# A change to a kernel

A Trainium2 kernel in raw Bass. Each change is traced through the code before it is run; then its result is given, and at the end why.

## The inputs

From the reference program:

~~~python
D_MODEL = 1024
BATCH = 1
SEQ = 256
DEPTH = 4
HEAD_DIM = 64
ROT_DIM = HEAD_DIM // 4
ROPE_THETA = 500000.0
N_MIXERS = 3
A_HEADS = D_MODEL // HEAD_DIM
A_KV_HEADS = 4
A_WINDOW = 128
WIN_BLK = 128
B_HEADS = D_MODEL // HEAD_DIM
B_GROUPS = ((128, 1), (512, 4), (2048, 16))
C_HEADS = D_MODEL // HEAD_DIM
MOBA_BLOCK = 256
MOBA_TOPK = 3
MOBA_QCHUNK = 16
D_FF = ((8 * D_MODEL + 3 * 256 - 1) // (3 * 256)) * 256
DN_ALPHA = (2 * DEPTH) ** 0.25
DN_BETA = (8 * DEPTH) ** -0.25
LN_EPS = 1e-5
NEG = -1e30
DEPTH_2 = 2
EPS = 1e-6
GM_WIDTH = 512
GM_GROUPS = 4
GM_GROUP_DIM = GM_WIDTH // GM_GROUPS
GM_CHUNK = 128
SSM_INNER = 1024
SSM_HEAD_DIM = 64
SSM_HEADS = SSM_INNER // SSM_HEAD_DIM
SSM_GROUPS = 2
SSM_STATE = 128
SSM_CONV = 4
SSM_CONV_DIM = SSM_INNER + 2 * SSM_GROUPS * SSM_STATE
SSM_CHUNK = 128
DA_HEADS = 4
DA_HEAD_DIM = 64
DA_V_DIM = 2 * DA_HEAD_DIM
DA_QK_WIDTH = DA_HEADS * 2 * DA_HEAD_DIM
DA_WIDTH = DA_HEADS * DA_V_DIM
ROPE_DIM = DA_HEAD_DIM // 4
def setup_inputs(seed=0):
    out = dict(first_inputs(seed))
    for name, value in second_inputs(seed + 1).items():
        if name != "x":
            out[name + "_2"] = value
    return out
def setup_inputs(seed=0):
    import zlib
    import numpy as np
    out = dict(_drawn_inputs(seed))
    spreads = {}
    factors = {'a_sinks': 5.842,
     'gm_v_norm_g_2': 3.828,
     'ssm_conv_b_2': 3.022,
     'da_q_norm_g_2': 3.16,
     'da_k_norm_g_2': 2.812,
     'ffn_conv_b_2': 3.193,
     'a_b_qkv': 3.241,
     'ssm_d_2': 2.752}
    for name, (base, spread) in spreads.items():
        noise = np.random.default_rng([zlib.crc32(name.encode()), seed]).standard_normal(out[name].shape)
        drawn = base * np.exp(spread * noise) if base else spread * noise
        out[name] = jnp.asarray(drawn.astype(out[name].dtype))
    for name, factor in factors.items():
        out[name] = (out[name] * factor).astype(out[name].dtype)
    return out
~~~

## The kernel

This version passes the check below. Parts that the changes do not touch are left out, as marked.

~~~python
import math
from collections import Counter
from contextlib import ExitStack
import numpy as np
import concourse.bass as bass
from concourse import mybir
F32 = mybir.dt.float32
F32R = mybir.dt.float32r
I32 = mybir.dt.int32
ALU = mybir.AluOpType
ACT = mybir.ActivationFunctionType
AX = mybir.AxisListType
# ... lines 13 to 70 left out
def stream_plan():
# ... lines 72 to 90 left out
            rows("b_w_o", 0, range(4))
        else:
            for hh in range(2):
                for part in range(3):
                    cols("c_w_qkv", 0, [part * 1024 + hh * 512])
            rows("c_w_o", 0, range(4))
        for n in range(NFF + 2):
            if n < NFF:
                cols("w_gate_up", i, [256 * n, FF + 256 * n])
            if n >= 2:
                rows("w_down", i, [n - 2])
    for l in range(2):
        cols("w_in_2", l, [512])
        for n in range(3):
            cols("w_in_2", l, [2048 + 512 * n])
        for s in (0, 1024, 1536, 4624, 3600, 4112):
            cols("w_in_2", l, [s])
        for b, br in enumerate("abc"):
            if b == 2:
                for d in range(2):
                    cols("w_in_2", l, [5136 + 1024 * b + 512 * d])
            for d in range(2):
                if b < 2:
                    cols("w_in_2", l, [5136 + 1024 * b + 512 * d])
                cols(f"w_branch_{br}_2", l, [512 * d], halves=(0, 1) if br == "b" else (0,))
        rows("w_out_2", l, range(4))
        for n in range(NFF + 2):
            if n < NFF:
                cols("ffn_w_up_2", l, [256 * n, FF + 256 * n])
            if n >= 2:
# ... lines 121 to 127 stand in the diff
PAIRS = ((0, 1), (2, 3))
UPS = ((4, 5), (6, 7))
class Order:
    def __init__(self):
        self.steps = []
        self.uses = Counter()
        self.use = {}
        self.count = Counter()
        self.mark = {}
        self.gone = {}
# ... lines 138 to 144 stand in the diff
        self.side, self.pre, self.late = [], [], []
        self.ring = 0
        self.groups = 0
        self.units = 0
    def step(self, *what):
        self.steps.append(what)
    def counts(self, sem, key, by=1):
        self.count[sem] += by
        self.mark[sem, key] = self.count[sem]
    def bank(self, key, b):
        self.use[key] = (b, self.uses[b])
        self.uses[b] += 1
    def aux(self, key):
        self.bank(key, RING[self.ring % 3])
        self.ring += 1
    def load_next(self):
        if self.loaded < NT:
            self.step("load", self.loaded)
            self.loaded += 1
    def halve_next(self):
        if self.halved < NT:
            self.step("hi", self.halved)
            self.lows.append(self.halved)
            self.halved += 1
    def low_now(self, on="V"):
        i = self.lows.pop(0)
# ... lines 171 to 177 stand in the diff
        self.used += 1
        while self.halved <= i:
            self.halve_next()
        while self.lows and self.lows[0] <= i:
            self.low_now()
        return i
    def gone_by_count(self, i):
        self.counts("gone", i)
        self.gone[i] = ("gone", self.mark["gone", i])
    def gone_by_bank(self, i, key):
        b, n = self.use[key]
# ... lines 189 to 196 stand in the diff
    def pump(self, n=1):
        if self.lows and not self.late and not self.closing:
            self.lowtick += 1
# ... lines 200 to 205 stand in the diff
            while self.side and next(self.side[0], "end") == "end":
                self.side.pop(0)
    def drive(self, gen, n=1):
        for _ in gen:
            self.pump(n)
    def drain(self):
        self.flush()
        while self.side:
            self.pump()
    def run(self, gen):
        for _ in gen:
            pass
    def tok_out(self, g, name, layer, c0, x, first=False, banks=None, then=None):
        c0 = c0 if isinstance(c0, tuple) else (c0,)
        banks = banks or PAIRS[self.groups % 2]
        self.groups += 1
        for t in range(2):
            self.bank(("tok", g, t), banks[t])
        held = {}
        for half, t in ((0, 0), (1, 0), (0, 1), (1, 1)) if first else ((0, 0), (0, 1), (1, 0), (1, 1)):
            if half not in held:
                held[half] = self.tile(("c", name, layer, c0, half))
            for k in (0, 2):
                done = half == t == 1 and k == 2
                self.step("tok", g, half, t, k, held[half], x)
                if done:
                    self.gone_by_bank(held[half], ("tok", g, 1))
                elif t and k == 2:
                    self.gone_by_count(held[half])
                if then and half == 1 and k == 2:
                    then(t)
                if first and half == 1 and t == k == 0:
                    while self.late:
                        self.late.pop(0)()
# ... lines 240 to 243 left out
        banks = banks or PAIRS[self.groups % 2]
        self.groups += 1
        for i in range(2):
            self.bank(("col", g, i), banks[i])
        for half, key in enumerate(keys):
            w = self.tile(key)
            last = half == len(keys) - 1
            for i in range(2):
                for s in range(2):
                    self.step("col", g, half, i, s, w, src, pairs[i][s], last)
                    if i and s:
                        if last:
                            self.gone_by_bank(w, ("col", g, 1))
                        else:
                            self.gone_by_count(w)
                    yield
            self.let_go(w)
    def row_acc(self, name, layer, blks, a, src, first, boundary=None, last_ready=None):
        held = [self.tile(("k", name, layer, blk)) for blk in blks]
        if first:
            for t in range(2):
                for c in range(2):
                    self.bank(("acc", a, t, c), 2 * t + c)
        if boundary is None:
            for n, w in enumerate(held):
                for t in range(2):
                    for k in range(2):
                        self.step("row", a, blks[n], t, k, w, src, first and n == 0 and k == 0, t == k == 1)
                        if t and k:
                            self.gone_by_count(w)
                        yield
# ... lines 275 to 281 stand in the diff
        self.closing = True
        for t in range(2):
            for n, w in enumerate(held[:-1]):
                for k in range(2):
                    self.step("row", a, blks[n], t, k, w, src, first and n == 0 and k == 0, t == k == 1)
                if t:
                    self.gone_by_count(w)
                    self.let_go(w)
                yield
            if last_ready and not t:
                yield from last_ready()
            if t:
                while self.lows:
                    self.low_now("G")
                between()
            for c in range(2):
                self.step("close", a, blks[-1], t, c, held[-1], src)
                if t and c:
                    self.gone_by_bank(held[-1], ("acc", a, 1, 1))
                    self.let_go(held[-1])
                closed(t, c)
                if t == 0:
                    yield
        self.closing = False
    def boundary(self, a, warm=True):
        later = []
        def parts(t):
            for q in range(2):
                self.bank(("turned", a + 1, t, q), 4 + 2 * t + q)
                self.counts("xf", (a + 1, t, q))
                self.counts("xhi", (a + 1, t, q))
# ... lines 313 to 350 left out
        def second():
            parts(1)
            while later:
                low()
        def finish():
            while later:
# ... lines 357 to 362 left out
            if a < 11:
                self.late.append(second)
# ... lines 365 to 369 left out
    def attention(self, a, n, mask, ready, consume, kidx, dv, sinks=None, tail=None, pace=7):
        due = []
        for v in range(n + 2):
            if v % 4 == 0 and v < n:
                while not ready(a + v // 4):
# ... lines 375 to 429 left out
    def project(self, name, layer, i, ready, boundary_of):
        a = 2 * i
        for blk in range(2):
            while blk not in ready:
                self.pump()
            self.drive(self.row_acc(name, layer, (blk,), a, "o", blk == 0), 6)
        while 2 not in ready:
            self.pump()
        end, finish = boundary_of(a, False)
        def last_ready():
            while 3 not in ready:
# ... lines 441 to 494 left out
    def mixer_bc(self, i):
# ... lines 496 to 498 left out
        for hh in range(2):
            for g in range(ng):
# ... lines 501 to 518 left out
                def heads(u=u, hh=hh, g=g, done=done):
                    while len(done) < 2:
# ... lines 521 to 540 left out
    def ffn(self, f, up, down, layer):
        a = 2 * f + 1
        acts = self.gated if f < 4 else self.convolved
        def middle(n, raw):
            if raw:
# ... lines 546 to 618 left out
    def mixer_2(self, l):
# ... lines 620 to 761 left out
        for p, part in enumerate("qk"):
            plain((part, u), 3600 + 512 * p, 2)
            while "xn" not in seen:
# ... lines 765 to 790 left out
        def attn():
            while len(done) < 2:
# ... lines 793 to 821 left out
        while "y" not in seen:
# ... lines 823 to 850 left out
    def beginning(self):
        self.step("begin")
        for _ in range(NRAW):
            self.load_next()
        self.halve_next()
# ... lines 856 to 861 left out
        self.halve_next()
# ... lines 863 to 882 left out
    def build(self):
# ... lines 884 to 896 left out
        assert self.used == NT and not self.late and not self.side and not self.pre
# ... lines 898 to 901 left out
        self.engine, self.sem, self.own = engine, sem, own
        self.n = 0
        self.seen = Counter()
    def wait_ge(self, name, value):
        if self.seen[name] < value:
            self.seen[name] = value
            self.engine.wait_ge(self.sem[name], value)
# ... lines 909 to 912 left out
def low_sem(o, i):
    return "lo" + o.low_on[i]
# ... lines 915 to 920 left out
def tensor_program(pe, o, B, sem):
    p = Lane(pe, sem, None)
    use, mark = o.use, o.mark
# ... lines 924 to 926 left out
    def weight_ready(w):
        p.wait_ge(low_sem(o, w), mark[low_sem(o, w), w])
# ... lines 929 to 945 left out
    def tok(g, half, t, k0, w, x):
# ... lines 947 to 960 left out
        elif k0 and t:
            last.then_inc(sem["gone"], 1)
# ... lines 963 to 978 left out
    def col(g, half, i, s, w, src, block, final):
# ... lines 980 to 996 left out
        elif s and i:
            last.then_inc(sem["gone"], 1)
# ... lines 999 to 1013 left out
    def row(a, blk, t, k, w, src, first, gone):
# ... lines 1015 to 1025 left out
        if gone:
            last.then_inc(sem["gone"], 1)
# ... lines 1028 to 1236 left out
    def yparts(l, t, q):
        b, n = use["yturn", l, t, q]
        p.wait_ge("yn", mark["yn", (l, t)])
        p.wait_ge(f"empty{b}", n)
        for k in range(4):
            kk = 4 * q + k
            last = tr(B.bank[b][:, 128 * k:128 * k + 128], B.y[:, t, 128 * kk:128 * kk + 128])
        last.then_inc(sem[f"full{b}"], 1)
    does = {"turn_x": turn_x, "tok": tok, "col": col, "row": row, "close": close, "parts": parts, "turn": turn,
            "score": score, "probs": probs, "pv": pv, "opart": opart, "turned_up": turned_up, "dt": dt, "dt_turn": dt_turn, "xs": xs,
            "ends": ends, "cb": cb, "state": state, "off": off, "decay": decay, "diag": diag, "mix": mix,
            "yparts": yparts}
    for what, *args in o.steps:
        if what in does:
            does[what](*args)
def scalar_program(ac, o, B, sem, ins):
    a = Lane(ac, sem, "own_a")
    use, mark = o.use, o.mark
    def act(out, i, f, bias=0.0, scale=1.0, acc=None):
        if acc is None:
            return ac.activation(out, i, f, bias=bias, scale=scale)
        return ac.activation(out, i, f, bias=bias, scale=scale, accum_out=acc)
    def copy(out, i):
        return ac.activation(out, i, ACT.Copy)
    def begin():
        ac.dma_start(B.cst[:, :], ins["consts"]).then_inc(sem["const"], 16)
        ac.dma_start(B.col[:, :], ins["cols"]).then_inc(sem["cols"], 16)
        ac.dma_start(B.posi[:, :], ins["positions"]).then_inc(sem["pos"], 16)
    def hi(i):
        s, r = i % NHL, i % NRAW
# ... lines 1267 to 1273 stand in the diff
        copy(B.act(0)[0][:, 4 * q:4 * q + 4, 128 * t:128 * t + 128],
             B.bank[b][:, :].rearrange("p (k n) -> p k n", k=4)).then_inc(sem["xhi"], 1)
    def angles():
        a.wait_ge("stat_v", mark["stat_v", "angle"])
        act(B.cc[:, :, :], B.ang[:, :, 0:16], ACT.Sin)
        act(B.ss[:, :, :], B.ang[:, :, 16:32], ACT.Sin).then_inc(sem["stat_a"], 1)
    def load_ab(i):
        ac.dma_start(B.abq[:, :], bcast(row(ins, f"abqkv{i // 3}"))).then_inc(sem["ab"], 16)
        ac.dma_start(B.sink[:, :], bcast(row(ins, "sinks"))).then_inc(sem["ab"], 16)
    def load_abo(j):
        if j:
            ac.dma_start(B.abo[:, :], bcast(row(ins, "abo1"))).then_inc(sem["abo"], 16)
    def warm(a_):
        a.wait_ge("eps", 2)
        act(B.st[:, 0, 30:31], B.eps[:, 0:1], ACT.Sqrt)
    def norm(a_, t):
        s = B.st[:, t, :]
        b, n = use["acc", a_, t, 1]
        a.wait_ge("stat_v", mark["stat_v", ("variance", a_, t)])
        act(s[:, 14:15], s[:, 13:14], ACT.Sqrt, bias=B.eps[:, 0:1]).then_inc(sem["stat_a"], 1)
        a.wait_ge("stat_v", mark["stat_v", ("shift", a_, t)])
        act(B.xn[:, t, 512:1024], B.bank[b][:, :], ACT.Identity, scale=s[:, 16:17],
            bias=s[:, 15:16]).then_inc(sem[f"empty{b}"], 1)
    def affine(a_, t):
        for h in range(2):
            c = slice(512 * h, 512 * h + 512)
            a.wait_ge("stat_v", mark["stat_v", ("affine", a_, t, h)])
            act(B.xn[:, t, c], B.x[:, t, c], ACT.Square, acc=B.st[:, t, 17 + h:18 + h]).then_inc(sem["stat_a"], 1)
    def square(a_, t, c):
        b, n = use["acc", a_, t, c]
# ... lines 1304 to 1312 left out
    def parts(x, t, q):
        b, n = use["turned", x, t, q]
        a.wait_ge("xf", mark["xf", (x, t, q)])
        copy(B.act(x)[0][:, 4 * q:4 * q + 4, 128 * t:128 * t + 128],
             B.bank[b][:, :].rearrange("p (k n) -> p k n", k=4)).then_inc(sem["xhi"], 1)
    def qk_in(part, u):
# ... lines 1319 to 1325 left out
        for t in range(2):
            b, n = use["tok", (part, u), t]
            a.wait_ge(f"full{b}", n + 1)
            copy(B.buf[part][:, t, :], B.bank[b][:, :]).then_inc(sem[f"empty{b}"], 1)
    def v_in(u):
        for t in range(2):
            b, n = use["tok", ("v", u), t]
            a.wait_ge(f"full{b}", n + 1)
            copy(B.v[B.slot(u)][:, t, :], B.bank[b][:, :]).then_inc(sem[f"empty{b}"], 1)
    def turn(key, t, buf, dst):
        b, n = use["turn", key, t]
        to = (B.qT if dst[0] == "q" else B.kT)[B.slot(dst[1])]
        a.wait_ge(f"full{b}", n + 1)
        copy(to[:, :, 128 * t:128 * t + 128],
# ... lines 1340 to 1351 left out
    def probs(first, v):
        b, n = use["T", first, v + 1, 0]
        a.wait_ge(f"full{b}", n + 1)
        copy(B.PT[0][:, 0:384], B.bank[b][:, 0:384]).then_inc(sem[o.copied[first, v, 0][0]], 1)
# ... lines 1356 to 1360 left out
    def opart(key, source):
# ... lines 1362 to 1364 left out
        copy(B.oh[:, 2 * blk:2 * blk + 2, :],
             B.bank[b][:, :].rearrange("p (k n) -> p k n", k=2)).then_inc(sem["ohi"], 1)
    def unturned(f):
        for t in range(2):
            b, n = use["tok", ("up", f), t]
            a.wait_ge(f"full{b}", n + 1)
            copy(B.PT[t][:, :], B.bank[b][:, :]).then_inc(sem[f"empty{b}"], 1)
# ... lines 1372 to 1379 left out
    def hhi(f, n, s):
# ... lines 1381 to 1385 left out
        copy(B.hh[n % 3][:, s, :], B.hf[:, s, :]).then_inc(sem["hhi"], 1)
# ... lines 1387 to 1393 left out
        for j, to in enumerate((B.sg, B.hf)):
# ... lines 1395 to 1411 left out
    def setup(l):
# ... lines 1413 to 1416 left out
        copy(B.wdh[:, :], B.colp(f"wdt{l}")).then_inc(sem["wdh"], 1)
# ... lines 1418 to 1440 left out
    def dt(l, x):
        b, n = use["dt", l]
        a.wait_ge(f"full{b}", n + 1)
        copy(B.dtT[:, :], B.bank[b][0:16, 0:256]).then_inc(sem[f"empty{b}"], 1)
# ... lines 1445 to 1449 left out
    def xs(l, t, q):
        b, n = use["xs", l, t, q]
        a.wait_ge(f"full{b}", n + 1)
        copy(B.xs[:, t, 512 * q:512 * q + 512], B.bank[b][:, :]).then_inc(sem[f"empty{b}"], 1)
    def ends(l):
# ... lines 1455 to 1458 left out
        copy(B.btok[:, :, :], B.bank[b][:, 128:384].rearrange("p (a b) -> p a b", a=2)).then_inc(sem[f"empty{b}"], 1)
    def state(l, g):
        b, n = use["state", l, g]
        a.wait_ge(f"full{b}", n + 1)
        copy(B.xn[:, 1, 512 * g:512 * g + 512], B.bank[b][:, :]).then_inc(sem[f"empty{b}"], 1)
# ... lines 1464 to 1475 left out
    def ya_hi(l, j):
        a.wait_ge("yam", mark["yam", (l, j)])
        copy(B.oh[:, 2 * j:2 * j + 2, :], B.sigs[0][:, 2 * j:2 * j + 2, :]).then_inc(sem["yahi"], 1)
# ... lines 1479 to 1509 left out
    def yparts(l, t, q):
# ... lines 1511 to 1519 left out
        for k in range(4):
            kk = 4 * q + k
            last = act(f[:, 128 * k:128 * k + 128], B.bank[b][:, 128 * k:128 * k + 128], ACT.Identity,
                       scale=g[:, kk:kk + 1])
        last.then_inc(sem[f"empty{b}"], 1)
        a.wait_ge(f"empty{b}", n + 1)
        copy(B.oh[:, 4 * q:4 * q + 4, 128 * t:128 * t + 128],
             f.rearrange("p (k n) -> p k n", k=4)).then_inc(sem["yhi"], 1)
    def mparts(l, j):
        d = j // 2
        b, n = use["col", ("gate", l, 2, 1), 1]
        a.wait_ge(f"full{b}", n + 1)
        a.wait_ge("mgv", mark["mgv", (l, d, j % 2)])
        copy(B.act(8)[0][:, 2 * j:2 * j + 2, :], B.merged[:, 2 * j:2 * j + 2, :]).then_inc(sem["mhi"], 1)
    does = {"begin": begin, "hi": hi, "turn_x": turn_x, "angles": angles, "load_ab": load_ab, "load_abo": load_abo,
            "warm": warm, "norm": norm, "affine": affine, "square": square, "rms": rms, "parts": parts,
            "qk_in": qk_in, "v_in": v_in, "turn": turn, "exp": exp, "probs": probs, "merge": merge,
            "opart": opart, "unturned": unturned, "silu": silu, "hhi": hhi, "tap": tap, "silu2": silu2,
            "gelu_v": gelu_v, "gm_squares": gm_squares, "setup": setup, "tap_b": tap_b, "silu_b": silu_b,
            "dt": dt, "softplus": softplus, "xs": xs, "ends": ends, "state": state, "decay": decay, "gelu_u": gelu_u,
            "ya_hi": ya_hi, "z": z, "head_roots": head_roots, "rms_y": rms_y, "sigmoid": sigmoid,
            "yparts": yparts, "mparts": mparts}
    for what, *args in o.steps:
        if what in does:
            does[what](*args)
def vector_program(ve, o, B, sem):
    v = Lane(ve, sem, "own_v")
    use, mark = o.use, o.mark
    def begin():
        ve.memset(B.eps[:, 0:1], LN_EPS).then_inc(sem["eps"], 1)
        ve.memset(B.eps[:, 1:2], RMS_EPS).then_inc(sem["eps"], 1)
# ... lines 1551 to 1557 stand in the diff
        xh, xl = B.act(0)
        v.wait_ge("xhi", mark["xhi", (0, t, q)])
        ve.tensor_tensor(xl[:, 4 * q:4 * q + 4, sl], B.bank[b][:, :].rearrange("p (k n) -> p k n", k=4),
                         xh[:, 4 * q:4 * q + 4, sl], ALU.subtract).then_inc(sem[f"empty{b}"], 1)
    def parts(x, t, q):
        b, n = use["turned", x, t, q]
        bk = B.bank[b]
        if x < 8:
            i, j = divmod(x - 1, 2)
            g, bias = B.colp(f"g{i}{j}"), B.colp(f"b{i}{j}")
        else:
            g, bias = B.colp(("ang0", "fng0", "ang1", "fng1")[x - 8]), None
        v.wait_ge("cols", 16)
        v.wait_ge(f"full{b}", n + 1)
        for k in range(4):
            kk, cs = 4 * q + k, slice(128 * k, 128 * k + 128)
            if bias is None:
                last = ve.tensor_scalar(bk[:, cs], bk[:, cs], g[:, kk:kk + 1], None, ALU.mult)
            else:
                last = ve.tensor_scalar(bk[:, cs], bk[:, cs], g[:, kk:kk + 1], bias[:, kk:kk + 1], ALU.mult, ALU.add)
        last.then_inc(sem["xf"], 1)
    def xlo(x, t, q):
        b, n = use["turned", x, t, q]
        sl = slice(128 * t, 128 * t + 128)
        xh, xl = B.act(x)
        v.wait_ge("xhi", mark["xhi", (x, t, q)])
        ve.tensor_tensor(xl[:, 4 * q:4 * q + 4, sl], B.bank[b][:, :].rearrange("p (k n) -> p k n", k=4),
                         xh[:, 4 * q:4 * q + 4, sl], ALU.subtract).then_inc(sem[f"empty{b}"], 1)
    def angles():
        ang, kf, ki = B.ang, B.kf, B.ki
# ... lines 1588 to 1633 left out
        B.stat_i = v.mine(ve.bn_stats(B.st[:, t, 6 * c:6 * c + 6], B.bank[b][:, :]))
# ... lines 1635 to 1737 left out
    def heads(a, pair, hh):
# ... lines 1739 to 1744 left out
        for i in range(2):
            c = 128 * p + 64 * i
            src, gone = values(a, pair, i)
            r = B.rl[:, s, 2 * i:2 * i + 2].unsqueeze(2).broadcast_to([128, 2, 64])
            ve.tensor_tensor(B.og[hh][:, :, c:c + 64], src, r, ALU.mult).then_inc(sem[gone], 1)
    def merge(u, p, g):
        c = slice(4 * p, 4 * p + 4)
        values(u, p, 1)
        if g == 0:
            for i in range(2):
                src, gone = values(u, p, i)
                ve.tensor_copy(B.og[0][:, :, 128 * p + 64 * i:128 * p + 64 * i + 64], src).then_inc(sem[gone], 1)
# ... lines 1757 to 1764 left out
        ve.tensor_tensor(e[:, 0, :], run_m, m0, ALU.subtract)
        ve.tensor_tensor(e[:, 1, :], run_m, m, ALU.subtract).then_inc(sem["stat_v"], 1)
# ... lines 1767 to 1779 left out
        for i in range(2):
            h = 128 * p + 64 * i
            src, gone = values(u, p, i)
            ve.tensor_tensor(B.og[g][:, :, h:h + 64], src,
                             e[:, 1, 2 * i:2 * i + 2].unsqueeze(2).broadcast_to([128, 2, 64]),
                             ALU.mult).then_inc(sem[gone], 1)
# ... lines 1786 to 1789 left out
        to = B.og[0][:, :, 128 * p:128 * p + 128]
        ve.tensor_tensor(to, to, B.og[g][:, :, 128 * p:128 * p + 128], ALU.add).then_inc(sem["merged"], 1)
    def opart(key, source):
# ... lines 1793 to 1795 left out
        ve.tensor_tensor(B.ol[:, 2 * blk:2 * blk + 2, :], B.bank[b][:, :].rearrange("p (k n) -> p k n", k=2),
                         B.oh[:, 2 * blk:2 * blk + 2, :], ALU.subtract).then_inc(sem[f"empty{b}"], 1)
# ... lines 1798 to 1805 left out
    def hlo(f, n, s):
        v.wait_ge("hhi", mark["hhi", (f, n, s)])
        ve.tensor_tensor(B.hl[n % 3][:, s, :], B.hf[:, s, :], B.hh[n % 3][:, s, :],
                         ALU.subtract).then_inc(sem["hlo"], 1)
# ... lines 1810 to 1823 left out
        for j, to in enumerate((B.sg, B.hf)):
# ... lines 1825 to 1852 left out
    def setup(l):
        lam_init = 0.8 - 0.6 * math.exp(-0.3 * l)
        v.wait_ge("wdh", mark["wdh", l])
        ve.tensor_tensor(B.wdl[:, :], B.colp(f"wdt{l}"), B.wdh[:, :], ALU.subtract).then_inc(sem["wdl"], 1)
# ... lines 1857 to 1864 left out
        i = v.mine(ve.tensor_tensor(B.lamt[:, 4:5], B.lamt[:, 2:3], B.lamt[:, 3:4], ALU.subtract))
# ... lines 1866 to 1868 left out
        B.am_i = v.mine(ve.tensor_scalar(B.am[:, :], B.am[:, :], -1.0, None, ALU.mult))
# ... lines 1870 to 1880 left out
    def softplus(l):
# ... lines 1882 to 1897 left out
        ve.tensor_tensor(q, ea, q, ALU.subtract).then_inc(sem["stat_v"], 1)
# ... lines 1899 to 1902 left out
        ve.scalar_tensor_tensor(out=dt, in0=dt, scalar=0.0, in1=ea, op0=ALU.max,
                                op1=ALU.add).then_inc(sem["dtv"], 1)
# ... lines 1905 to 1956 left out
    def ya_lo(l, j):
        sl = slice(2 * j, 2 * j + 2)
        v.wait_ge("yahi", mark["yahi", (l, j)])
        ve.tensor_tensor(B.ol[:, sl, :], B.sigs[0][:, sl, :], B.oh[:, sl, :], ALU.subtract).then_inc(sem["yalo"], 1)
# ... lines 1961 to 1981 left out
    def differ(u, g, l):
# ... lines 1983 to 1994 left out
        for t in range(2):
# ... lines 1996 to 2001 left out
            ve.scalar_tensor_tensor(out=to, in0=B.bank[b][:, 384:512], scalar=B.rl[:, s, t:t + 1], in1=to,
                                    op0=ALU.mult, op1=ALU.subtract).then_inc(sem[f"empty{b}"], 1)
    def yparts(l, t, q):
        sl = slice(128 * t, 128 * t + 128)
        v.wait_ge("yhi", mark["yhi", (l, t, q)])
        ve.tensor_tensor(B.ol[:, 4 * q:4 * q + 4, sl], B.full[:, q, :].rearrange("p (k n) -> p k n", k=4),
                         B.oh[:, 4 * q:4 * q + 4, sl], ALU.subtract).then_inc(sem["ylo"], 1)
# ... lines 2009 to 2014 left out
            b3 = B.bank[b][:, :].rearrange("p (s n) -> p s n", s=2)
            v.wait_ge(f"full{b}", n + 1)
            v.wait_ge(f"empty{bg}", ng + 1)
            if b_ == 0:
                ve.tensor_tensor(out, b3, s3, ALU.mult).then_inc(sem[f"empty{b}"], 1)
                continue
            ve.tensor_tensor(s3, b3, s3, ALU.mult).then_inc(sem[f"empty{b}"], 1)
            if b_ == 2:
                v.wait_ge(f"empty{b}", n + 1)
                v.wait_ge("mgg", mark["mgg", (l, d, j)])
                ve.tensor_tensor(out, out, s3, ALU.add).then_inc(sem["mgv"], 1)
    def mparts(l, j):
        sl = slice(2 * j, 2 * j + 2)
        xh, xl = B.act(8)
        v.wait_ge("mhi", mark["mhi", (l, j)])
        ve.tensor_tensor(xl[:, sl, :], B.merged[:, sl, :], xh[:, sl, :], ALU.subtract).then_inc(sem["mlo"], 1)
    does = {"begin": begin, "loV": lo, "turn_x": turn_x, "parts": parts, "xlo": xlo, "angles": angles, "add": add, "norm": norm,
            "affine": affine, "rms": rms, "sinks": sinks, "scale_x": scale_x, "kv_in": kv_in, "rope_v": rope_v, "q_bias": q_bias,
            "score": score, "probs": probs, "heads": heads, "merge": merge,
            "opart": opart, "gate": gate, "hlo": hlo, "taps": taps, "gate2": gate2, "gm_squares": gm_squares,
            "gm_norm": gm_norm, "setup": setup, "taps_b": taps_b, "softplus": softplus, "cb": cb, "off": off,
            "build": build, "diag": diag, "mixed": mixed, "ya_lo": ya_lo, "head_roots": head_roots,
            "head_scale": head_scale, "norm_y": norm_y, "differ": differ, "yparts": yparts, "branch": branch,
            "mparts": mparts}
    for what, *args in o.steps:
        if what in does:
            does[what](*args)
def pool_program(ge, o, B, sem):
    g = Lane(ge, sem, "own_g")
    use, mark = o.use, o.mark
# ... lines 2045 to 2051 stand in the diff
        ge.tensor_scalar(B.gt[:, :], B.gt[:, :], ALPHA, None, ALU.mult)
        i = g.mine(ge.tensor_scalar(B.bt[:, :], B.bt[:, :], ALPHA, None, ALU.mult))
        g.wait_ge("own_g", i)
        B.gb_i = g.mine(ge.tensor_tensor(B.bt[:, :], B.bt[:, :], B.abo[:, :], ALU.add))
    def carry(a, t):
        normal_ready(g, o, a, t)
        g.wait_ge("gb", 32 * (a + 1))
        if a == 5:
            g.wait_ge("own_g", B.gb_i)
        i = g.mine(ge.tensor_tensor(B.x[:, t, :], B.xn[:, t, :], B.gt[:, :], ALU.mult))
        g.wait_ge("own_g", i)
        ge.tensor_tensor(B.x[:, t, :], B.x[:, t, :], B.bt[:, :], ALU.add).then_inc(sem["xg"], 1)
    def rope(key, buf, table):
        u, n = key[1], 8
        b4 = B.buf[buf][:, :, :].rearrange("p t (h d) -> p t h d", d=64)
        cct, sst = (B.cc, B.ss) if table == "one" else (B.cc2, B.ss2)
        if table == "one":
            g.wait_ge("tables", 1)
        for t in range(2):
            if table == "two":
                g.wait_ge("headn", mark["headn", key] - 1 + t)
            else:
                b, m = use["tok", key, t]
                g.wait_ge(f"empty{b}", m + 1)
            c = cct[:, t:t + 1, :].broadcast_to([128, n, 16])
            s1 = sst[:, t:t + 1, 0:8].broadcast_to([128, n, 8])
            s2 = sst[:, t:t + 1, 8:16].broadcast_to([128, n, 8])
            r, x16 = B.rtmp[:, t, 0:n, :], b4[:, t, :, 0:16]
            ge.tensor_tensor(r[:, :, 0:8], b4[:, t, :, 8:16], s1, ALU.mult)
            i = g.mine(ge.tensor_tensor(r[:, :, 8:16], b4[:, t, :, 0:8], s2, ALU.mult))
            g.wait_ge("own_g", i)
            i = g.mine(ge.tensor_tensor(x16, x16, c, ALU.mult))
            g.wait_ge("own_g", i)
            ge.tensor_tensor(x16, x16, r, ALU.add).then_inc(sem["rope"], 1)
    def fill(a, v, at):
# ... lines 2087 to 2093 left out
        to = B.S2[s].rearrange("p (h c) -> p h c", h=2)[:, :, 128:386:257]
        ge.tensor_copy(to, B.nsink[:, at:at + 2].unsqueeze(2).broadcast_to([128, 2, 2])).then_inc(sem["filled"], 1)
    def merge(u, p, k):
# ... lines 2097 to 2099 left out
        to = B.og[0][:, :, 128 * p:128 * p + 128].rearrange("p t (h d) -> p t h d", d=64)
        g.wait_ge("stat_v", mark["stat_v", ("weights", u, p)])
        ge.tensor_tensor(to, to, e0, ALU.mult).then_inc(sem["merge_g"], 1)
    def setup(l):
# ... lines 2104 to 2106 left out
        ge.tensor_tensor(w3, w3, B.U.unsqueeze(1).broadcast_to([128, 4, 128]), ALU.mult).then_inc(sem["wst"], 1)
    def xs(l, t, q):
# ... lines 2109 to 2114 left out
        i = g.mine(ge.tensor_tensor(y3, x3, B.sm("dsk")[:, hs].unsqueeze(2).broadcast_to([128, 8, 64]), ALU.mult))
        g.wait_ge("dtv", mark["dtv", l])
        g.wait_ge("own_g", i)
        ge.tensor_tensor(x3, x3, B.dt[:, t, hs].unsqueeze(2).broadcast_to([128, 8, 64]),
                         ALU.mult).then_inc(sem["xsg"], 1)
    def xde(l):
# ... lines 2121 to 2123 left out
        ge.tensor_tensor(B.xn[:, 0, :].rearrange("p (h d) -> p h d", d=64),
                         B.xs[:, 0, :].rearrange("p (h d) -> p h d", d=64),
                         B.ea[:, 1, :].unsqueeze(2).broadcast_to([128, 16, 64]), ALU.mult).then_inc(sem["xde"], 1)
    def off(l, k):
# ... lines 2128 to 2131 left out
        ge.tensor_tensor(out, out, B.full[:, k, :], ALU.add).then_inc(sem["offg"], 1)
    def decay(l, n):
# ... lines 2134 to 2140 left out
        ge.tensor_tensor(e3, e3, B.cbm[:, i:i + 1, :].broadcast_to([128, 4, 128]), ALU.mult).then_inc(sem["decays"], 1)
    def gate_z(l):
# ... lines 2143 to 2145 left out
        for t in range(2):
# ... lines 2147 to 2149 left out
            ge.tensor_tensor(B.y[:, t, :], B.y[:, t, :], B.z[t][:, :, :].rearrange("p q n -> p (q n)"),
                             ALU.mult).then_inc(sem["gz"], 1)
    def head_squares(key, buf):
# ... lines 2153 to 2165 left out
        for t in range(2):
            last = ge.tensor_tensor(B.full[:, t, :], B.buf[buf][:, t, :], B.buf[buf][:, t, :], ALU.mult)
        last.then_inc(sem["squares"], 1)
    def head_scale(key, buf):
        n, width = B.heads_of(buf)
        gain = B.sm({"q": "qg", "k": "kg", "yo": "sub"}[buf]).unsqueeze(1).broadcast_to([128, n, width])
        for t in range(2):
            g.wait_ge("stat_v", mark["stat_v", ("shares",) + key] - 1 + t)
            b3 = B.buf[buf][:, t, :].rearrange("p (h d) -> p h d", d=width)
            ge.tensor_tensor(b3, b3, gain, ALU.mult).then_inc(sem["headn"], 1)
    def subscale(u, l):
        lam_init = 0.8 - 0.6 * math.exp(-0.3 * l)
        for t in range(2):
            g.wait_ge("headn", mark["headn", ("sub", u)] - 1 + t)
            ge.tensor_scalar(B.og[0][:, t, :], B.og[0][:, t, :], 1.0 - lam_init, None,
                             ALU.mult).then_inc(sem["yog"], 1)
    def branch(l, b_, d):
        if b_ != 1:
            return
        for j in range(2):
            b, n = use["col", ("br", l, 1, d), j]
            out = B.merged[:, 4 * d + 2 * j:4 * d + 2 * j + 2, :]
            g.wait_ge(f"empty{b}", n + 1)
            ge.tensor_tensor(out, out, B.sigs[d][:, 2 * j:2 * j + 2, :], ALU.add).then_inc(sem["mgg"], 1)
    does = {"loG": lo, "scale_gb": scale_gb, "carry": carry, "rope": rope, "fill": fill,
            "merge": merge, "setup": setup, "xs": xs, "xde": xde, "off": off, "decay": decay, "gate_z": gate_z,
            "head_squares": head_squares, "head_scale": head_scale, "subscale": subscale, "branch": branch}
    for what, *args in o.steps:
        if what in does:
            does[what](*args)
def sync_program(se, o, B, sem, ins, out):
    s = Lane(se, sem, None)
    use, mark = o.use, o.mark
    def begin():
# ... lines 2200 to 2207 stand in the diff
    def load_gb(a):
        if a:
            for t in range(2):
                s.wait_ge("xg", mark["xg", (a - 1, t)])
        i, j = divmod(a, 2)
        se.dma_start(B.gt[:, :], bcast(row(ins, f"g{i}{j}"))).then_inc(sem["gb"], 16)
        se.dma_start(B.bt[:, :], bcast(row(ins, f"b{i}{j}"))).then_inc(sem["gb"], 16)
    def load_abo(j):
        if j == 0:
            se.dma_start(B.abo[:, :], bcast(row(ins, "abo0"))).then_inc(sem["abo"], 16)
    def load_mix(l):
        if l == 0:
            s.wait_ge("xnv", mark["xnv", ("scaled", 7, 1)])
            s.wait_ge("xna", mark["xna", ("scaled", 7, 1)])
        else:
            s.wait_ge("yog", mark["yog", 12])
            s.wait_ge("yam", mark["yam", (0, 1)])
        se.dma_start(B.small[:, :], bcast(row(ins, f"small{l}"))).then_inc(sem["small"], 16)
        se.dma_start(B.bc5[:, :], bcast(row(ins, f"gmg{l}"))).then_inc(sem["gmg"], 16)
        se.dma_start(B.wst[:, :], ins["ws"][l]).then_inc(sem["ws"], 16)
    def load_gmb(l):
        for t in range(2):
            s.wait_ge("vnorm", mark["vnorm", (l, t)])
        se.dma_start(B.bc5[:, :], bcast(row(ins, f"gmb{l}"))).then_inc(sem["gmb"], 16)
    def store(t, c):
        b, n = use["acc", 11, t, c]
        h = slice(512 * c, 512 * c + 512)
        s.wait_ge(f"empty{b}", n + 1)
        se.dma_start(out[0, 128 * t:128 * t + 128, h], B.x[:, t, h]).then_inc(sem["out"], 16)
    does = {"begin": begin, "load": load, "load_mask": load_mask, "load_gb": load_gb, "load_abo": load_abo,
            "load_mix": load_mix, "load_gmb": load_gmb, "store": store}
    for what, *args in o.steps:
        if what in does:
            does[what](*args)
    s.wait_ge("out", 64)
def row(ins, name):
    a, w = ROWS[name]
    return ins["rows"][:, a:a + w]
def bcast(r):
    return r.broadcast_to([128, r.shape[1]])
class Buffers:
    def __init__(self, nc, ctx):
        def sb(name, shape, dt=F32, stack=ctx):
            return stack.enter_context(nc.sbuf_tensor(name, shape, dt))
        def several(n, name, shape, dt=F32):
            return [sb(f"{name}{i}", shape, dt) for i in range(n)]
        self.bank = [ctx.enter_context(nc.psum_tensor(f"b{i}", [128, 512], F32)) for i in range(8)]
        self.cst = sb("cst", [128, CONSTS["_n"]])
        self.col = sb("col", [128, COLS["_n"]])
        self.x = sb("x", [128, 2, D])
        self.msk = sb("msk", [128, 5, 384])
        self.acts = sb("xh", [128, 2064], F32R), sb("xl", [128, 2064], F32R)
        self.eps = sb("eps", [128, 2])
# ... lines 2261 to 2269 stand in the diff
        self.m = several(4, "m", [128, 16])
        self.l = several(4, "l", [128, 16])
        self.rtmp = sb("rtmp", [128, 2, 8, 16])
        self.nsink = sb("nsink", [128, 32])
        self.rl = sb("rl", [128, 2, 16])
        self.og = several(3, "og", [128, 2, 512])
        self.oh, self.ol = sb("oh", [128, 8, 256], F32R), sb("ol", [128, 8, 256], F32R)
        self.v, self.qT = [sb("v0", [128, 2, 512])], [sb("qT0", [128, 4, 256])]
        self.kT = [sb("kT0", [128, 4, 256])]
        with ExitStack() as one:
            self.gt, self.bt = sb("gt", [128, D], F32, one), sb("bt", [128, D], F32, one)
            self.abo, self.abq = sb("abo", [128, D], F32, one), sb("abq", [128, 1536], F32, one)
            self.sink, wsm = sb("sink", [128, 32], F32, one), sb("wsm", [128, 4, 16], F32, one)
            self.kept_m = sb("kept_m", [128, 16], F32, one)
            self.v.append(sb("v1", [128, 2, 512], F32, one))
            self.qT.append(sb("qT1", [128, 4, 256], F32, one))
            self.kT.append(sb("kT1", [128, 4, 256], F32, one))
            self.posi, self.posf = sb("posi", [128, 2], I32, one), sb("posf", [128, 2], F32, one)
            self.ang, self.kf = sb("ang", [128, 2, 32], F32, one), sb("kf", [128, 2, 32], F32, one)
            self.ki = sb("ki", [128, 2, 32], I32, one)
        self.xb = sb("xb", [128, 12, 256])
        self.xs, self.y = sb("xs", [128, 2, D]), sb("y", [128, 2, D])
        self.sigs = several(2, "sigs", [128, 4, 256])
        self.btok = sb("btok", [128, 2, 128])
        self.small, self.bc5 = sb("small", [128, SMALL_W]), sb("bc5", [128, 512])
        self.wst = sb("wst", [128, 512])
        self.wdh, self.wdl = sb("wdh", [128, 128], F32R), sb("wdl", [128, 128], F32R)
        self.dt, self.dA = sb("dt", [128, 2, 16]), sb("dA", [128, 2, 16])
        self.dtT = sb("dtT", [16, 256])
        self.ea, self.am = sb("ea", [128, 2, 16]), sb("am", [128, 16])
# ... lines 2300 to 2305 stand in the diff
        self.mask = {k: self.msk[:, n, :] for n, k in enumerate(MASKS)}
        halves = [self.xn[:, t, :].rearrange("p (t n) -> p t n", t=2) for t in range(2)]
        self.buf = {"q": halves[0], "k": halves[1], "yo": self.og[0][:, :, :]}
        self.run_m, self.run_l, self.ew = wsm[:, 0, :], wsm[:, 1, :], wsm[:, 2:4, :]
        self.hh = [self.oh[:, 2 * n:2 * n + 2, :] for n in range(3)]
        self.hl = [self.ol[:, 2 * n:2 * n + 2, :] for n in range(3)]
        self.S = [big[:, 386 * i:386 * i + 386] for i in range(4)]
        self.S2 = [big[:, 772 * i:772 * i + 772] for i in range(2)]
        self.E = [big[:, 512 * i:512 * i + 512] for i in range(3)]
        self.hf = self.E[0][:, :].rearrange("p (s n) -> p s n", s=2)
        self.sg = self.E[1][:, :].rearrange("p (s n) -> p s n", s=2)
        self.cbm = self.E[2][:, :].rearrange("p (i n) -> p i n", i=4)
        self.merged = self.xb[:, 0:8, :]
        self.z, self.vn = [self.og[1], self.og[2]], self.og[0]
    def con(self, name):
        a, n = CONSTS[name]
        return self.cst[:, a:a + n]
    def colp(self, name):
        a, n = COLS[name]
        return self.col[:, a:a + n]
    def sm(self, name):
        a, n = SMALL[name]
        return self.small[:, a:a + n]
    def act(self, x):
# ... lines 2330 to 2338 stand in the diff
        return (4, 128) if buf == "yo" else (8, 64)
SEMS = ["const", "cols", "pos", "x", "ab", "abo", "gb", "mask0", "mask1", "small", "gmg", "gmb", "ws", "out",
        "own_v", "own_a", "own_g", "hi", "loV", "loG", "gone", "xf", "xhi", "xnv", "xna", "xg", "stat_v",
        "stat_a", "eps", "tables", "rope", "sinks", "filled", "scored", "exp", "copied_a", "copied_v", "ohi", "merge_g", "merged", "silu",
        "hhi", "hlo", "cva", "cvv", "gate", "xb", "vnorm", "wdh", "wdl", "lamv", "wst", "dtv", "dav", "xsg", "ea",
        "xde", "offg", "built", "decays", "yam", "yahi", "yalo", "squares", "headn", "gz", "yn", "yog", "yhi", "ylo",
        "mgg", "mgv", "mhi", "mlo"]
def program(nc, ins, out):
    o = Order().build()
    with ExitStack() as ctx:
        names = SEMS + [f"w{i}" for i in range(NRAW)] + [f"{w}{b}" for w in ("full", "empty") for b in range(8)]
        sem = {n: ctx.enter_context(nc.semaphore(f"s_{n}")) for n in names}
        B = Buffers(nc, ctx)
        block = ctx.enter_context(nc.Block())
        @block.sync
        def _(e):
            sync_program(e, o, B, sem, ins, out)
        @block.scalar
        def _(e):
            scalar_program(e, o, B, sem, ins)
        @block.vector
        def _(e):
            vector_program(e, o, B, sem)
        @block.gpsimd
        def _(e):
            pool_program(e, o, B, sem)
        @block.tensor
        def _(e):
            tensor_program(e, o, B, sem)
def _consts():
# ... lines 2369 to 2460 left out
~~~

## The check

Each version is built for the chip and then run in the instruction-level simulator with its race detector on. The run must end, and the outputs must be finite and agree with the reference within bounds. A version can fail by a data race, a semaphore race, a deadlock, NaN or inf, wrong values, a read of memory that it has not written, or a refusal by the build. The simulator fills memory that was never written with NaN and refuses most reads of bytes that still belong to an earlier tile.

## Change 1, to the kernel above

~~~diff
--- before.py
+++ after.py
@@ -121,7 +121,7 @@
                 rows("ffn_w_down_2", l, [n - 2])
     return plan
 PLAN = stream_plan()
-NRAW, NHL = 3, 3
+NRAW, NHL = 5, 4
 NT = len(PLAN)
 RING = (4, 5, 6)
 SB, TB = (4, 5), (6, 7)
@@ -138,7 +138,7 @@
         self.scored, self.copied = {}, {}
         self.loaded = self.halved = self.used = 0
         self.lows = []
-        self.lowtick = 0
+        self.lowtick = self.hightick = 0
         self.closing = False
         self.low_on = {}
         self.freed = set(range(-NHL, 0))
@@ -171,7 +171,6 @@
         self.low_on[i] = on
         self.counts("lo" + on, i)
         self.step("lo" + on, i)
-        self.load_next()
     def tile(self, want):
         i = self.used
         assert PLAN[i] == want, (PLAN[i], want)
@@ -189,8 +188,10 @@
         self.gone[i] = (f"full{b}", n + 1)
     def let_go(self, i):
         self.freed.add(i)
-        while self.halved < min(self.used + NHL - 1, NT) and self.halved - NHL in self.freed:
-            self.halve_next()
+        self.load_next()
+        self.hightick = 0
+    def may_halve(self):
+        return self.halved < min(self.used + NHL - 1, NT) and self.halved - NHL in self.freed
     def flush(self):
         while self.pre:
             self.run(self.pre.pop(0))
@@ -200,6 +201,11 @@
             if self.lowtick >= 2:
                 self.low_now()
                 self.lowtick = 0
+        if self.may_halve() and not self.late and not self.closing:
+            self.hightick += 1
+            if self.hightick >= 2:
+                self.halve_next()
+                self.hightick = 0
         if self.pre and next(self.pre[0], "end") == "end":
             self.pre.pop(0)
         for _ in range(n):
@@ -275,7 +281,7 @@
                 self.let_go(w)
             return
         closed, between = boundary
-        if self.halved == self.used:
+        while self.may_halve():
             self.halve_next()
         while self.lows:
             self.low_now()
@@ -1267,7 +1273,7 @@
         a.wait_ge(f"w{r}", 16 * (i // NRAW + 1))
         if i >= NHL:
             a.wait_ge(*o.gone[i - NHL])
-        copy(B.whi[s][:, :], B.raw[r][:, :]).then_inc(sem["hi"], 1)
+        copy(B.whi[s][:, :], B.raw[r]).then_inc(sem["hi"], 1)
     def turn_x(t, q):
         b, n = use["turned", 0, t, q]
         a.wait_ge(f"full{b}", n + 1)
@@ -1551,7 +1557,7 @@
     def lo(i):
         s, r = i % NHL, i % NRAW
         v.wait_ge("hi", i + 1)
-        ve.tensor_tensor(B.wlo[s][:, :], B.raw[r][:, :], B.whi[s][:, :], ALU.subtract).then_inc(sem["loV"], 1)
+        ve.tensor_tensor(B.wlo[r][:, :], B.raw[r], B.whi[s][:, :], ALU.subtract).then_inc(sem["loV"], 1)
     def turn_x(t, q):
         b, n = use["turned", 0, t, q]
         sl = slice(128 * t, 128 * t + 128)
@@ -2045,7 +2051,7 @@
     def lo(i):
         s, r = i % NHL, i % NRAW
         g.wait_ge("hi", i + 1)
-        ge.tensor_tensor(B.wlo[s][:, :], B.raw[r][:, :], B.whi[s][:, :], ALU.subtract).then_inc(sem["loG"], 1)
+        ge.tensor_tensor(B.wlo[r][:, :], B.raw[r], B.whi[s][:, :], ALU.subtract).then_inc(sem["loG"], 1)
     def scale_gb(a):
         g.wait_ge("gb", 32 * (a + 1))
         g.wait_ge("abo", 32)
@@ -2200,8 +2206,8 @@
         se.dma_start(B.x[:, :, :], ins["x"].rearrange("o (t p) d -> p (o t) d", p=128)).then_inc(sem["x"], 16)
     def load(i):
         if i >= NRAW:
-            s.wait_ge(low_sem(o, i - NRAW), mark[low_sem(o, i - NRAW), i - NRAW])
-        se.dma_start(B.raw[i % NRAW][:, :], ins["w"][i]).then_inc(sem[f"w{i % NRAW}"], 16)
+            s.wait_ge(*o.gone[i - NRAW])
+        se.dma_start(B.wlo[i % NRAW][:, :], ins["w"][i].bitcast(F32R)).then_inc(sem[f"w{i % NRAW}"], 16)
     def load_mask(n):
         m = (slice(0, 1), slice(1, 5))[n]
         se.dma_start(B.msk[:, m, :], ins["masks"][:, m, :]).then_inc(sem[f"mask{n}"], 16)
@@ -2261,9 +2267,8 @@
         self.xn = sb("xn", [128, 2, D])
         self.full = sb("full", [128, 2, 512])
         self.st = sb("st", [128, 2, 32])
-        self.raw = several(NRAW, "raw", [128, 2048])
+        self.wlo = several(NRAW, "raw", [128, 2048], F32R)
         self.whi = several(NHL, "whi", [128, 2048], F32R)
-        self.wlo = several(NHL, "wlo", [128, 2048], F32R)
         self.cc, self.ss = sb("cc", [128, 2, 16]), sb("ss", [128, 2, 16])
         big = sb("S", [128, 1552])
         self.PT = several(2, "PT", [128, 512])
@@ -2300,6 +2305,7 @@
         self.lamt = sb("lamt", [128, 8])
         self.qst = sb("qst", [128, 2, 16])
         self.qtmp = sb("qtmp", [128, 128])
+        self.raw = [r[:, :].bitcast(F32) for r in self.wlo]
         self.ident, self.U, self.SL = self.con("ident"), self.con("U"), self.con("SL")
         self.cc2 = self.con("cc2").rearrange("p (t n) -> p t n", t=2)
         self.ss2 = self.con("ss2").rearrange("p (t n) -> p t n", t=2)
@@ -2330,9 +2336,9 @@
         at = 8 if x in (0, 2, 4, 6) else 0
         return [a[:, at:at + 2048].rearrange("p (k n) -> p k n", k=8) for a in self.acts]
     def cols_of(self, w):
-        return [b[w % NHL][:, :].rearrange("p (k n) -> p k n", k=4) for b in (self.whi, self.wlo)]
+        return [b.rearrange("p (k n) -> p k n", k=4) for b in (self.whi[w % NHL][:, :], self.wlo[w % NRAW][:, :])]
     def rows_of(self, w):
-        return [b[w % NHL][:, :].rearrange("p (k n) -> p k n", k=2) for b in (self.whi, self.wlo)]
+        return [b.rearrange("p (k n) -> p k n", k=2) for b in (self.whi[w % NHL][:, :], self.wlo[w % NRAW][:, :])]
     def slot(self, u):
         return 0 if KIND[u] == "d" else u % 2
     def heads_of(self, buf):
~~~

### Trace

1. The diff, hunk by hunk.
 - `NRAW, NHL = 5, 4`: five raw slots, four high slots.
 - `self.hightick = 0`: a new host-side counter.
 - `low_now` loses `self.load_next()`.
 - `let_go` now calls `load_next()` and resets `hightick`. The halving loop moves out, its condition becoming `may_halve`.
 - `pump` halves one tile on every second eligible tick.
 - `row_acc` replaces `if self.halved == self.used` by `while self.may_halve()`.
 - ACT `hi` reads `B.raw[r]`, now an access pattern rather than a tensor.
 - Vector and Pool `lo` write `B.wlo[r]` in place of `B.wlo[s]`.
 - SP `load` waits on `o.gone[i - NRAW]` and writes `B.wlo[i % NRAW]` from `ins["w"][i].bitcast(F32R)`.
 - `Buffers`: `wlo` becomes five F32R tensors named "raw", the old `wlo` goes, and `raw` becomes a list of F32 views of it.
 - `cols_of` and `rows_of` index high by `w % NHL` and low by `w % NRAW`.

2. Space. A [128, 2048] 4-byte tensor takes 8192 bytes per partition. Before: 3 + 3 + 3 = 9 tensors, 73728 bytes. After: 5 + 4 = 9 tensors, 73728 bytes. Growth is zero. Two more semaphores, `w3` and `w4`, come from `range(NRAW)`. `SEMS` has fewer than 90 names, and with 5 and 16 more the total stays well under 256.

3. Names. `self.raw` is made after `self.wlo`, from `r[:, :].bitcast(F32)`. `B.raw[r]` is used without `[:, :]` in all three printed readers, which suits an access pattern. In `cols_of`, `self.wlo[w % NRAW][:, :]` is sliced before `rearrange`. The names fit.

4. Does the in-place low write overtake the high read? For i = 0: `hi(0)` waits `w0 >= 16`, copies slot 0 to `whi[0]` and increments `hi` to 1. `lo(0)` waits `hi >= 1`, then writes `wlo[0] = raw[0] - whi[0]`. Input and output are the same bytes, element for element, both four bytes wide, with no shift between them. For i = 7: r = 2, s = 3, the wait is `w2 >= 32`, and `lo` waits `hi >= 8`. `halve_next` emits `hi` in rising order, so the count names the tile. The read of the raw slot is finished before the overwrite.

5. Does a new load overwrite a low half still in use? For i = 5, `load(5)` waits `o.gone[0]`, either a `gone` count attached to a matmul or a `full{b}` count attached to one. Those sit on the last matmul using the tile, by `elif k0 and t` and its companions. The Trainium skill says on its TensorE page that matmuls start and complete in program order, so that increment covers earlier reads. `weight_ready` makes those matmuls follow the low write, which itself follows `hi`. All earlier accesses of slot 0 are therefore ordered before `load(5)`. Dropping the low-semaphore wait is covered by this longer chain.

6. Is `w{r}` ambiguous? Slot 0 receives tiles 0, 5, 10. `load(5)` cannot issue until tile 0 was consumed, so the 16 increments of tile 0 are complete. `hi(5)` waits `16 * (5 // 5 + 1) = 32`. One DMA is in flight per semaphore.

7. High slots. `hi(4)` writes `whi[0]` after `gone[0]`. The low operation that read `whi[0]` finished before the matmuls that gave `gone[0]`. `freed` starts as {-4..-1}, so tiles 0 to 3 pass `may_halve` and from 4 onward tile i-4 must have been let go. No overlap is found.

8. Can loads starve? `beginning` emits loads 0..4 and each `let_go` adds one, so after m releases 5 + m loads exist. `tile()` may force `hi(i)` with at most i tiles earlier used. A load is absent only if five are unreleased, and the printed holders keep up to two at once in `project`. Each `let_go` follows the recording of its `gone`, as in `row_acc`. If releases came out of order, SP would wait a little longer for an earlier tile, which the PE can still finish from resident tiles. For the last trips `load_next` stops at `NT`, and NT releases supply more than the NT-5 needed. `tok_out`'s `let_go` site falls in omitted lines, so this rests on the printed ones.

9. The pump condition. `halve_next` runs only when `may_halve()` holds, so `hi` waits on a tile whose last matmul is already earlier in `steps`. In `row_acc`, the `while` ends because `halved` reaches `used + 3` or an unfreed slot. The lows are then drained and `closing` set. No cycle appears.

10. Is the new load operand legal for its engine? The line is `se.dma_start(B.wlo[i % NRAW][:, :], ins["w"][i].bitcast(F32R))`. `se` is the sync engine, hence a hardware-generated DMA. Before, the destination was `B.raw[i % NRAW][:, :]`, built with the default `dt=F32`, and the source carried no bitcast. Now the destination is F32R. At first sight both sides share a dtype, so it looks like a plain copy.

11. The Trainium skill's DMA page states otherwise. Casting during DMA is tied to the GpSimd queue and enforced at build time. A float32r source is read as float32, so a float32r destination always counts as a cast. The source bitcast therefore cancels out: source float32, destination float32r, a cast on SP. The other printed DMAs (`gt`, `bt`, `x`, `msk`, `cst`, `col`, `abq`, `wst`) target F32 tensors, except `posi`, an I32 target fed by `ins["positions"]`. None has a float32r destination. The matching F32 view `B.raw` exists but is not the destination. `load(0)`, the first load emitted by `beginning`, already meets the rule.

12. Weighing. The ordering of loads, high halves and low halves closes through `hi`, `weight_ready` and `gone`, and space is unchanged. What remains is the DMA with an F32R destination on the sync queue, which by the cited rule is a cast that only GpSimd may issue. It is met while the kernel is built, on every schedule, ahead of any runtime behaviour. The residual doubt is whether the builder really treats equal F32R dtypes as a cast. The forecast is a build refusal.

Verdict before the run: the build refuses it (chance of passing: 27 in 100).

### Result

The version was refused by the build.

~~~text
ValueError: only gpsimd can initiate dmas that cast (dtypes that differ, or float32r to float32r), but attempted to cast in_=AP(tensor=DRamTensorHandle(name='in_w', shape=VecI64([362, 128, 2048]), dtype=dt.float32r, base_partition=0, manual_sbuf_range=None, manual_base_name=None, donated_from=None), offset=0, ap=[[2048, 128], [1, 2048]], const_val=None, runtime_checks=(), dep_tracking_offset=None) to out=AP(tensor=SBTensorHandle(name='raw0', shape=VecI64([128, 2048]), dtype=dt.float32r, base_partition=0, manual_sbuf_range=None, manual_base_name=None, donated_from=None), offset=0, ap=[[2048, 128], [1, 2048]], const_val=None, runtime_checks=(), dep_tracking_offset=None)
  line 2359, in program: @block.sync
  line 2361, in _: sync_program(e, o, B, sem, ins, out)
  line 2247, in sync_program: does[what](*args)
  line 2210, in load: se.dma_start(B.wlo[i % NRAW][:, :], ins["w"][i].bitcast(F32R)).then_inc(sem[f"w{i % NRAW}"], 16)
~~~

## Trying a fix

Steps 10 and 11 found this fault. The message names `in_w` and `raw0`, both dt.float32r, at line 2210 in `load`, the float32r to float32r case. The repair must give the sync queue float32 on both sides, over the same bytes, which the views in `B.raw` already supply.

~~~diff
--- before.py
+++ after.py
@@ -2208,5 +2208,5 @@
         if i >= NRAW:
             s.wait_ge(*o.gone[i - NRAW])
-        se.dma_start(B.wlo[i % NRAW][:, :], ins["w"][i].bitcast(F32R)).then_inc(sem[f"w{i % NRAW}"], 16)
+        se.dma_start(B.raw[i % NRAW], ins["w"][i]).then_inc(sem[f"w{i % NRAW}"], 16)
     def load_mask(n):
         m = (slice(0, 1), slice(1, 5))[n]
~~~

Both sides of the load are now float32, so the sync queue makes a plain copy into the same slot, as before the change. Space and semaphore counts stay. The remaining risk is a second fault behind the refusal: a check that wants float32r matmul operands written as float32r, which the `lo` writes still satisfy, or an ordering or starvation fault in omitted callers of `let_go`, which the build did not reach. Chance of passing: 77 in 100.

The patched version was refused by the build.

~~~text
DOES NOT COMPILE: [INTERNAL_ERROR] [NCC_INLA001] Unhandled exception with message: === BIR verification failed ===
Reason: Instruction output is consumed by FP32r matmult I-8739 but is not rounded to FP32r
Instruction: I-53
Opcode: DMACopy
Instruction Source: (DMACopy: I-53)Source Kernel "kernel:"File "kernel.py",line 2210
Output index: 0
Argument AP:
Access Pattern: [[2048,128],[1,2048]]
Offset: 0
Memory Location: {raw0}@SB<0,51584>(128x8192)#Internal DebugInfo: <raw0||[128, 2048]>
[cut]
~~~

### A second try, on top of the first

The first refusal is gone, but the first patch fell short: its float32 destination meets a second rule. The new message names DMACopy I-53 at line 2210, output `raw0` in SBUF, pattern [[2048,128],[1,2048]], consumed by FP32r matmult I-8739 without being rounded to FP32r. The change made `wlo` and `raw` one tensor, which `cols_of` and `rows_of` give to the matmuls, so the load and the `lo` writes each need a float32r output. The `lo` writes have one; the load through `B.raw` has not. Only gpsimd may issue such a DMA, by the first message. The load can therefore move to the Pool queue with its float32r operands restored. There its wait on `gone` also holds up `rope` and `carry`, so `let_go` must emit load i only once tile i - NRAW is freed.

~~~diff
--- before.py
+++ after.py
@@ -189,5 +189,6 @@
     def let_go(self, i):
         self.freed.add(i)
-        self.load_next()
+        while self.loaded < NT and self.loaded - NRAW in self.freed:
+            self.load_next()
         self.hightick = 0
     def may_halve(self):
@@ -2046,5 +2047,5 @@
         if what in does:
             does[what](*args)
-def pool_program(ge, o, B, sem):
+def pool_program(ge, o, B, sem, ins):
     g = Lane(ge, sem, "own_g")
     use, mark = o.use, o.mark
@@ -2053,4 +2054,8 @@
         g.wait_ge("hi", i + 1)
         ge.tensor_tensor(B.wlo[r][:, :], B.raw[r], B.whi[s][:, :], ALU.subtract).then_inc(sem["loG"], 1)
+    def load(i):
+        if i >= NRAW:
+            g.wait_ge(*o.gone[i - NRAW])
+        ge.dma_start(B.wlo[i % NRAW][:, :], ins["w"][i].bitcast(F32R)).then_inc(sem[f"w{i % NRAW}"], 16)
     def scale_gb(a):
         g.wait_ge("gb", 32 * (a + 1))
@@ -2194,5 +2199,5 @@
             g.wait_ge(f"empty{b}", n + 1)
             ge.tensor_tensor(out, out, B.sigs[d][:, 2 * j:2 * j + 2, :], ALU.add).then_inc(sem["mgg"], 1)
-    does = {"loG": lo, "scale_gb": scale_gb, "carry": carry, "rope": rope, "fill": fill,
+    does = {"load": load, "loG": lo, "scale_gb": scale_gb, "carry": carry, "rope": rope, "fill": fill,
             "merge": merge, "setup": setup, "xs": xs, "xde": xde, "off": off, "decay": decay, "gate_z": gate_z,
             "head_squares": head_squares, "head_scale": head_scale, "subscale": subscale, "branch": branch}
@@ -2205,8 +2210,4 @@
     def begin():
         se.dma_start(B.x[:, :, :], ins["x"].rearrange("o (t p) d -> p (o t) d", p=128)).then_inc(sem["x"], 16)
-    def load(i):
-        if i >= NRAW:
-            s.wait_ge(*o.gone[i - NRAW])
-        se.dma_start(B.raw[i % NRAW], ins["w"][i]).then_inc(sem[f"w{i % NRAW}"], 16)
     def load_mask(n):
         m = (slice(0, 1), slice(1, 5))[n]
@@ -2241,5 +2242,5 @@
         s.wait_ge(f"empty{b}", n + 1)
         se.dma_start(out[0, 128 * t:128 * t + 128, h], B.x[:, t, h]).then_inc(sem["out"], 16)
-    does = {"begin": begin, "load": load, "load_mask": load_mask, "load_gb": load_gb, "load_abo": load_abo,
+    does = {"begin": begin, "load_mask": load_mask, "load_gb": load_gb, "load_abo": load_abo,
             "load_mix": load_mix, "load_gmb": load_gmb, "store": store}
     for what, *args in o.steps:
@@ -2368,5 +2369,5 @@
         @block.gpsimd
         def _(e):
-            pool_program(e, o, B, sem)
+            pool_program(e, o, B, sem, ins)
         @block.tensor
         def _(e):
~~~

Every printed writer of `raw0` now has a float32r output, and the one DMA among them is on gpsimd, so both refusals should close. Space and semaphores stay. The guard makes each Pool wait name a matmul already earlier in `steps`. The main risks are a cast that rounds the weights, which would empty the low halves and spoil the values, a verifier that still does not count a DMA as rounding, and a left-out caller that stalls. Chance of passing: 55 in 100.

The patched version passed the check.

The run confirms that loads on the Pool queue with a float32r destination pass the build, and that the simulated values stay within bounds; the version was not run on a chip. The patch cures the fault. The `freed` guard was not tested alone, and that each Pool wait names a matmul earlier in `steps` rests, for the left-out call of `let_go`, on lines not printed. Given up, beside any rounding of the weights by the cast: SP no longer issues the loads, so Pool work queues behind their waits.

## Why change 1 failed

Two rules of the build decide this case. The first is on the Trainium skill's DMA page: a float32r source is read as float32, so a float32r destination always casts, and a cast belongs to GpSimd. Equal dtypes on both sides do not make a plain copy.

The second showed once the first was avoided with a float32 view. When a compute step such as `hi` or `lo`, or a load from a kernel input, writes a tensor that an FP32r matmul reads, it must write it with a float32r output. A bitcast to float32 on the destination does not give the tensor another name.

Before the change neither rule was touched. The loads wrote F32 tensors of their own, `raw`, that fed only the high and low steps, while the matmuls read `whi` and `wlo`, both written by compute instructions with float32r outputs. Making `raw` a view of `wlo` put the load itself among the writers of a matmul operand.

On a chip. The build refuses this version, so no program exists and nothing reaches a chip.

The trace in hindsight. The forecast was right. Step 11 decided it, correcting step 10's "looks like a plain copy", and the result settles step 12's residual doubt. Step 11's remark that the "matching F32 view `B.raw` exists but is not the destination" points at a way out that the build also refuses. The patched version keeps the float32r destination and changes the queue. Step 11's list of "other printed DMAs" leaves out `abo`, `sink`, `small`, `bc5` and the store to `out`; none of the four on-chip ones is float32r. Step 8's "printed holders keep up to two at once in `project`" rests on a left-out call: the printed one there passes `(blk,)`, one tile, and the two held at once that are printed are `held` in `tok_out`. Step 7 leaves out that `may_halve` also needs `halved < used + 3`, so tile 3 does not pass before one tile is used. Step 9's "runs only when `may_halve()` holds" is true in `pump` and `row_acc` but not elsewhere: `tile()` and `beginning` call `halve_next` without asking it. Step 8 rested partly on an omitted `let_go` site, and step 5 on omitted calls of `weight_ready`.

To carry over. When a change makes a DMA write a float32r tensor, check which queue issues it and who reads the tensor: off the GpSimd queue the load is refused as a cast even with the source bitcast to float32r, and a load from a kernel input through a float32 view of a tensor that FP32r matmuls read is refused as not rounded. Issue the load from GpSimd with its float32r destination, or load into a float32 tensor that no such matmul reads.
